# A change to a kernel

A Trainium2 kernel in Tile. Each change is traced through the code before it is run; then its result is given, and at the end why.

## The inputs

From the reference program:

~~~python
D_MODEL = 1024
BATCH = 1
SEQ = 2048
DEPTH = 1
LRU_W = 256
LRU_BLOCKS = 4
LRU_BLOCK_W = LRU_W // LRU_BLOCKS
LRU_C = 8.0
CONV_W = 4
MLSTM_HEADS = 4
MLSTM_HEAD_DIM = 64
MLSTM_W = MLSTM_HEADS * MLSTM_HEAD_DIM
MLSTM_CHUNK = 64
SB_HEADS = 4
SB_HEAD_DIM = 64
SB_W = SB_HEADS * SB_HEAD_DIM
SB_BLOCK = 128
FF = ((8 * D_MODEL // 3 + 255) // 256) * 256
EPS = 1e-6
SPLIT_SIZES = (LRU_W, LRU_W, 2 * MLSTM_W, MLSTM_W, MLSTM_W, MLSTM_HEADS, MLSTM_HEADS,
               SB_W, SB_W, SB_W, D_MODEL, D_MODEL, D_MODEL)
IN_COLS = sum(SPLIT_SIZES)
kernel_name = "hybrid_rglru_mlstm_stickbreaking_block"
_drawn_inputs = setup_inputs
def setup_inputs(seed: int = 0) -> dict:
    key = jax.random.key(seed)
    ks = jax.random.split(key, 24)
    f32 = jnp.float32
    D = D_MODEL
    def nrm(k, shape, fan_in):
        return jax.random.normal(k, shape, f32) * (fan_in ** -0.5)
    a0 = jax.random.uniform(ks[8], (DEPTH, LRU_W), f32, 0.9, 0.999)
    s0 = a0 ** (1.0 / LRU_C)
    lru_lambda = jnp.log(s0) - jnp.log1p(-s0)
    fg_b = (jnp.linspace(3.0, 6.0, MLSTM_HEADS, dtype=f32)[None, :]
            + 0.1 * jax.random.normal(ks[11], (DEPTH, MLSTM_HEADS), f32))
    return {
        "x": jax.random.normal(ks[0], (BATCH, SEQ, D), f32),
        "norm_mix_g": 1.0 + 0.02 * jax.random.normal(ks[1], (DEPTH, D), f32),
        "w_in": nrm(ks[2], (DEPTH, D, IN_COLS), D),
        "conv_lru_w": nrm(ks[3], (DEPTH, CONV_W, LRU_W), CONV_W),
        "lru_wa": nrm(ks[4], (DEPTH, LRU_BLOCKS, LRU_BLOCK_W, LRU_BLOCK_W), LRU_BLOCK_W),
        "lru_ba": 0.02 * jax.random.normal(ks[5], (DEPTH, LRU_W), f32),
        "lru_wx": nrm(ks[6], (DEPTH, LRU_BLOCKS, LRU_BLOCK_W, LRU_BLOCK_W), LRU_BLOCK_W),
        "lru_bx": 0.02 * jax.random.normal(ks[7], (DEPTH, LRU_W), f32),
        "lru_lambda": lru_lambda,
        "conv_mlstm_w": nrm(ks[9], (DEPTH, CONV_W, 2 * MLSTM_W), CONV_W),
        "mlstm_ig_b": 0.1 * jax.random.normal(ks[10], (DEPTH, MLSTM_HEADS), f32),
        "mlstm_fg_b": fg_b,
        "w_out_lru": nrm(ks[12], (DEPTH, LRU_W, D), LRU_W),
        "w_out_mlstm": nrm(ks[13], (DEPTH, MLSTM_W, D), MLSTM_W),
        "w_out_sb": nrm(ks[14], (DEPTH, SB_W, D), SB_W),
        "w_o": nrm(ks[15], (DEPTH, D, D), D),
        "norm_ffn_g": 1.0 + 0.02 * jax.random.normal(ks[16], (DEPTH, D), f32),
        "w_ffn_in": nrm(ks[17], (DEPTH, D, 2 * FF), D),
        "w_ffn_out": nrm(ks[18], (DEPTH, FF, D), FF),
        "final_norm_g": 1.0 + 0.02 * jax.random.normal(ks[19], (D,), f32),
    }
def setup_inputs(seed=0):
    import zlib
    import numpy as np
    out = dict(_drawn_inputs(seed))
    spreads = {}
    factors = {'norm_mix_g': 4.175,
     'lru_ba': 8.0,
     'lru_bx': 8.0,
     'mlstm_ig_b': 134.801,
     'norm_ffn_g': 4.13,
     'final_norm_g': 22.714}
    for name, (base, spread) in spreads.items():
        noise = np.random.default_rng([zlib.crc32(name.encode()), seed]).standard_normal(out[name].shape)
        drawn = base * np.exp(spread * noise) if base else spread * noise
        out[name] = __import__('jax').numpy.asarray(drawn.astype(out[name].dtype))
    for name, factor in factors.items():
        out[name] = (out[name] * factor).astype(out[name].dtype)
    return out
~~~

## The kernel

This version passes the check below. Parts that the changes do not touch are left out, as marked.

~~~python
from contextlib import ExitStack, nullcontext
from functools import partial
import concourse.bass as bass
import concourse.tile as tile
from concourse import mybir
from concourse.masks import make_identity
F32 = mybir.dt.float32
FR = mybir.dt.float32r
F16 = mybir.dt.float16
BF = mybir.dt.bfloat16
I32 = mybir.dt.int32
AF = mybir.ActivationFunctionType
ALU = mybir.AluOpType
PSUM = bass.MemoryType.PSUM
DRAM = bass.MemoryType.DRAM
P = 128
T = 2048
CH = 512
NCH = T // CH
NB = CH // P
KT = 8
FF = 2816
NFT = FF // P
NPAIR = NFT // 2
# ... lines 25 to 27 left out
T3, B11, B21, B22, T1, T2, T4 = range(7)
WCOL = 1056
class Trunk:
    def __init__(self, ctx, tc, ins, out):
        self.ctx, self.tc, self.nc = ctx, tc, tc.nc
        self.I = ins
# ... lines 34 to 38 left out
    def setup(self):
        nc = self.nc
        cp = self.cp = self.pool("const", 1)
        self.ps = self.pool("ps", 1, space=PSUM)
        dr = self.pool("dram", 1, space=DRAM)
# ... lines 44 to 49 left out
        self.nhalf = cp.tile([P, NB], F32, name="nhalf")
        nc.vector.memset(self.nhalf, -0.5)
        self.dR = dr.tile([NCH, P, CH], F32, name="dR")
        self.dQ = dr.tile([2, 2, P, T], F32, name="dQ")
        self.dK = dr.tile([2, 2, P, T], F32, name="dK")
# ... lines 55 to 61 stand in the diff
        self.dA = dr.tile([2, NPAIR, P, 7, 2, CH], F16, name="dA")
        self.dX2 = dr.tile([KT, 2, P, CH], F32, name="dX2")
        self.rs1 = [cp.tile([P, NB], F32, name=f"rs1{c}") for c in range(NCH)]
        self.rs2 = [cp.tile([P, NB], F32, name=f"rs2{c}") for c in range(NCH)]
        nc.scalar.activation(self.rs1[0], self.nhalf, AF.Square)
    def first_constants(self):
        self.g1 = self.cp.tile([P, KT], F32, name="g_mix")
        self.nc.sync.dma_start(self.g1, self.I["g_mix"])
    def constants(self):
        nc, cp = self.nc, self.mp
        def const(name, shape, cp=cp):
            t = cp.tile(shape, F32, name=name)
            nc.sync.dma_start(t, self.I[name])
# ... lines 75 to 83 left out
        nc.sync.dma_start(self.bif, self.I["bif"].to_broadcast([P, 8]))
        self.bd = {}
        for nm in ("wa", "wx"):
            for j in range(2):
                t = self.mp.tile([P, P], F32, name=f"bd{nm}{j}")
                nc.vector.memset(t, 0.0)
                for u in range(2):
                    nc.sync.dma_start(
                        t[64 * u : 64 * u + 64, 64 * u : 64 * u + 64], self.I[nm][2 * j + u]
# ... lines 93 to 117 left out
        V.scalar_tensor_tensor(p, p, 1.0, y, op0=ALU.add, op1=ALU.mult)
        V.tensor_scalar(out, p, 2.0, None, op0=ALU.mult)
    AM = 0.5
    NH = 10
# ... lines 122 to 128 stand in the diff
    RP = "ss"
    MT = "zs"
    WL = 0.0
    WG = 0.0
    phase = "S"
    WH = 0.0
    HL = 0.5
    NA = 0.0
# ... lines 137 to 144 stand in the diff
    def first(self, on):
        return self.tc.high_priority(self.HO) if on else nullcontext()
    def turn(self, key, share):
        n = self.turns.get(key, 0)
        self.turns[key] = n + 1
        return int((n + 1) * share) > int(n * share)
    def hi(self, dst, src, eng):
        nc = self.nc
        if eng == "A":
            nc.scalar.activation(dst, src, AF.Copy)
        elif eng == "V":
# ... lines 156 to 158 left out
    def split(self, hi, lo, src, eng, pool=False):
        self.hi(hi, src, eng)
        (self.nc.gpsimd if pool else self.nc.vector).tensor_tensor(lo, src, hi.bitcast(F32), op=ALU.subtract)
    def weights(self, src, ncol):
# ... lines 163 to 166 left out
        with self.first(self.HP & 1):
            self.nc.sync.dma_start(raw[:, :ncol], src)
            self.split(wh[:, :ncol], wl[:, :ncol], raw[:, :ncol], "P" if self.turn("wh", self.WH if self.phase == "S" else self.WG) else "A",
                       self.turn("wl", self.WL if self.phase == "S" else 0.0))
        return wh, wl
    def dense(self, ps, w, terms, start=True, stop=True):
# ... lines 173 to 179 left out
    def sum_squares(self, pool, xs):
        nc = self.nc
        acc = pool.tile([P, CH], F32, tag="nacc", name="nacc", bufs=1)
        for k in range(KT):
            x = xs(k)
            if k == 0:
                nc.scalar.activation(acc, x, AF.Square)
            else:
                sq = pool.tile([P, CH], F32, tag="h32", name="nsq", bufs=2)
                nc.scalar.activation(sq, x, AF.Square)
                (nc.gpsimd if self.turn("na", self.NA) else nc.vector).tensor_tensor(acc, acc, sq, op=ALU.add)
        return acc
    def rstd(self, pool, acc, tag, bufs, ps="m", copy=True, sqrt=False, ps0=None, rs=None):
        rs = self.rstd_columns(pool, acc, ps0 or ps, sqrt, rs)
        return self.spread(self.diagonals(pool, rs, tag, bufs), pool, tag, bufs, ps, copy)
    def rstd_columns(self, pool, acc, ps0, sqrt=False, rs=None):
        nc, V = self.nc, self.nc.vector
        pss = self.psum(ps0, "pss")
        for b in range(NB):
            nc.tensor.matmul(
                pss[:, b : b + 1], acc[:, b * P : (b + 1) * P], self.ones[:, 0:1], start=True, stop=True
# ... lines 201 to 203 left out
        if sqrt:
            nc.scalar.activation(rs, pss[:, :NB], AF.Sqrt, scale=1.0 / 1024.0, bias=self.eps)
            V.reciprocal(rs, rs)
        else:
            V.tensor_scalar(rs, pss[:, :NB], 1.0 / 1024.0, 1e-6, op0=ALU.mult, op1=ALU.add)
            nc.gpsimd.tensor_tensor(rs, rs, self.nhalf, op=ALU.pow)
        return rs
    def diagonals(self, pool, rs, tag, bufs):
        V = self.nc.vector
        dg = pool.tile([P, NB, P], F32, tag=tag, name="ndg", bufs=bufs)
        for b in range(NB):
            V.tensor_scalar(dg[:, b, :], self.idn, rs[:, b : b + 1], None, op0=ALU.mult)
        return dg
    def spread(self, dg, pool, tag, bufs, ps, copy=False):
        nc = self.nc
        psr = self.psum(ps, "psr")
        for b in range(NB):
            nc.tensor.matmul(psr[:, b * P : (b + 1) * P], self.ones, dg[:, b, :], start=True, stop=True)
        if not copy:
            return psr
        R = pool.tile([P, CH], F32, tag=tag, name="R", bufs=bufs)
        nc.scalar.activation(R, psr, AF.Copy)
        return R
    def make_h(self, pool, src, g, R, dst, ks=range(KT)):
        nc, V = self.nc, self.nc.vector
        hs = []
        for k in ks:
            with self.first(self.HP & 2):
                h32 = pool.tile([P, CH], F32, tag="h32", name="h32", bufs=2)
                V.scalar_tensor_tensor(h32, src(k), g[:, k : k + 1], R, op0=ALU.mult, op1=ALU.mult)
                hh, hl = dst(k)
                self.split(hh, hl, h32, "A", self.turn("hl", self.HL))
            hs.append((hh, hl))
# ... lines 237 to 239 left out
    def x_tile(self, c, k, tag="x", bufs=2):
        x = self.hp.tile([P, CH], F32, tag=tag, name="x", bufs=bufs)
        self.nc.sync.dma_start(x, self.I["xT"][c, k])
        return x
    def h_unscaled(self):
# ... lines 245 to 247 left out
        for k in range(KT):
            if k % 4 == 2:
                self.w0.append(self.weights(self.I["wMV"][k // 4], 1056))
            n = self.NBE
            x = self.ap.tile([P, CH], F32, tag="be" if k < n else "ya", name="x", bufs=n if k < n else 1)
            nc.sync.dma_start(x, self.I["xT"][0, k])
# ... lines 254 to 256 left out
            V.scalar_tensor_tensor(hl, x, g, hh.bitcast(F32), op0=ALU.mult, op1=ALU.subtract)
            xs.append(x)
            hs.append((hh, hl))
        return hs, xs
    def stat(self, c, xs=None):
        p = self.hp
        acc = self.sum_squares(p, lambda k: xs[k] if xs else self.x_tile(c, k))
        R = self.rstd(p, acc, "R", 2, ps="m" if xs else "d", rs=self.rs1[c])
        self.nc.sync.dma_start(self.dR[c], R)
        return R
    def h_of_chunk(self, c):
        p = self.hp
        R = p.tile([P, CH], F32, tag="R", name="R", bufs=2)
        self.nc.sync.dma_start(R, self.dR[c])
        return self.make_h(p, lambda k: self.x_tile(c, k), self.g1, R, lambda k: [p.tile([P, CH], FR, tag="h" + e, name="h" + e, bufs=self.NH) for e in "hl"])
    def S(self, c, hs, at=None):
        nc, V, A = self.nc, self.nc.vector, self.nc.scalar
        I, mp = self.I, self.mp
        st = {}
        R = rs = None
        self.pt = 0
        def psum():
            tag = "d"
            if at and self.pt < self.PT:
                tag = "dzs"[self.pt % 3]
                self.pt += 1
            return self.psum(tag, "psd")
        def scaled(ps):
            if not at:
                return ps
            t = mp.tile([P, CH], F32, tag="cv", name="scl", bufs=1)
            V.tensor_tensor(t, ps, R, op=ALU.mult)
            return t
        def proj(i):
            w = self.weights(I["wS"][i], 1024)
            ps = psum()
            self.dense(ps, w, [(self.wslice(w, k), hs[k]) for k in range(KT)])
            return ps
        def tproj(name, n, per, after=None):
            pss = []
            ws = self.w0 if after else [self.weights(I[name][u], 4 * n) for u in range(2)]
            for b in range(NB):
                ps = psum()
# ... lines 300 to 309 left out
                else:
                    pss.append(ps)
            if after is not None:
                after()
                for b in range(NB):
                    per(b, pss[b])
# ... lines 316 to 319 left out
        def mv(b, ps):
            r = rs[:, b : b + 1] if at else 1.0
            A.activation(vaug[:, b, :, 0:64], ps[:, :256].rearrange("p (h d) -> p h d", h=4), AF.Copy, scale=r)
            V.scalar_tensor_tensor(ifb[:, b, :], ps[:, 256:264], r, self.bif, op0=ALU.mult, op1=ALU.add)
        def first_stat():
            nonlocal R, rs
            R, rs = at()
        tproj("wMV", 264, mv, first_stat if at else None)
        st["vaug"], st["ifb"] = vaug, ifb
        def halo(tag, j, ps):
# ... lines 330 to 334 left out
            if at:
                V.tensor_tensor(x[:, 3:], ps, R, op=ALU.mult)
# ... lines 337 to 429 left out
    def mlstm(self, c, st):
# ... lines 431 to 456 left out
        br = row("sg")
# ... lines 458 to 474 left out
        V.tensor_tensor(Mr, mt[:, 1:], br, op=ALU.subtract)
        dec = row("dec")
        mpv = mt[:, 0:CH].rearrange("p (b t) -> p b t", b=NB)[:, :, 0:1].to_broadcast([4, NB, P])
        V.tensor_tensor(
            dec.rearrange("p (b t) -> p b t", b=NB), mpv, Mr.rearrange("p (b t) -> p b t", b=NB), op=ALU.subtract
        )
        dr = self.dRow[c]
        nc.sync.dma_start(dr[0], Mr)
        nc.sync.dma_start(dr[1], dec)
# ... lines 484 to 491 left out
        nc.sync.dma_start(ex[:, 0 : 4 * CH], dr[0:1].rearrange("o h t -> o (h t)").to_broadcast([P, 4 * CH]))
        for h in range(4):
            us = slice(64 * (h % 2), 64 * (h % 2) + 64)
            ds = slice((4 + h // 2) * CH, (5 + h // 2) * CH)
            nc.sync.dma_start(ex[us, ds], dr[1, h : h + 1, :].to_broadcast([64, CH]))
        V.tensor_scalar(ex[:, 6 * CH :], psg[:, 16:32], -1.0, None, op0=ALU.mult)
        D = ex[:, 0 : 4 * CH].rearrange("p (g t) -> p g t", t=P)
        V.tensor_tensor(
            D, gc.rearrange("p h b -> p (h b)").unsqueeze(2).to_broadcast([P, 16, P]), D, op=ALU.subtract
        )
        nc.gpsimd.affine_select(
            out=D, in_=D, pattern=[[0, 16], [1, P]], compare_op=ALU.is_ge, fill=-1e30, base=0, channel_multiplier=-1
# ... lines 504 to 506 left out
        for p in range(2):
# ... lines 508 to 529 left out
            for b in range(NB):
# ... lines 531 to 535 left out
                states.append(s)
# ... lines 537 to 539 left out
            for u in range(2):
                h = 2 * p + u
                us = slice(64 * u, 64 * u + 64)
                pss = pst("pss")
                for b in range(NB):
                    bs = slice(b * P, (b + 1) * P)
                    PE.matmul(pss[:, bs], k[us, bs], q[us, bs], start=True, stop=True)
                PT = PTs[u]
                V.tensor_tensor(PT, PT, pss.rearrange("p (b t) -> p b t", b=NB), op=ALU.mult)
# ... lines 549 to 564 left out
    def attn(self, c, pairs=(0, 1)):
# ... lines 566 to 568 left out
        for p in pairs:
            y = ap.tile([P, CH], F32, tag="ya", name="ya", bufs=1)
            for u in range(2):
# ... lines 572 to 579 left out
                pav = self.psum("av", "pav")
                for kc in range(c, -1, -1):
# ... lines 582 to 591 left out
                    for i in range(NB):
                        w = (i + 1) * P if top else CH
                        qs = slice(i * P, (i + 1) * P)
                        pz = self.psum("z", "pz")
# ... lines 596 to 602 left out
                        if top:
                            for tl, fill in ((ka, 1.0), (be, 0.0)):
                                nc.gpsimd.affine_select(
                                    out=tl[:, w - P : w], in_=tl[:, w - P : w], pattern=[[-1, P]],
                                    compare_op=ALU.is_ge, fill=fill, base=-1, channel_multiplier=1,
# ... lines 608 to 616 left out
                        at = be
                        eng = nc.gpsimd if self.turn("am", self.AM) else V
                        eng.tensor_tensor(at[:, :w], be[:, :w], cb[:, 1 : w + 1], op=ALU.mult)
                        As.append(at)
                    yield
                    for j in range(NB):
                        i0 = j if top else 0
                        js = slice(j * P, (j + 1) * P)
                        pt = self.psum("s", "pt")
# ... lines 626 to 634 left out
                    yield
# ... lines 636 to 640 left out
        nc, cp = self.nc, self.cp
# ... lines 642 to 654 left out
        nc, V, cp = self.nc, self.nc.vector, self.cp
        ga = cp.tile([P, 1], BF, name="ga" + name, bufs=1)
        self.squares(g, ga, cp.tile([P, KT], mybir.dt.uint8, name="gj" + name))
# ... lines 658 to 664 left out
        return gs, offh
    def squares(self, src, acc, junk):
        with self.nc.allow_low_precision(reason="only the exponent of the sum is used"):
            self.nc.scalar.activation(junk, src, AF.Square, accum_out=acc)
# ... lines 669 to 675 stand in the diff
        V.tensor_scalar(t, ps[:, 0:1].bitcast(I32), 24, None, op0=ALU.logical_shift_right)
        return t
    def power(self, t, off, a=""):
        V, cp = self.nc.vector, self.cp
        n = off.shape[-1]
        e = cp.tile([P, 5], I32, tag=a + "scx", name=a + "scx", bufs=2)[:, :n]
        V.scalar_tensor_tensor(e, self.sgn[:, 5 - max(n, 2) :][:, :n], t, off, op0=ALU.mult, op1=ALU.add)
# ... lines 683 to 692 stand in the diff
    def wforms(self, src, n, off):
        nc, wk, G = self.nc, self.wk, self.nc.gpsimd
        raw = wk.tile([P, 4, n], F32, tag="raw", name="raw", bufs=2)
        nc.sync.dma_start(raw, src)
        yield
        acc = self.cp.tile([P, 1], BF, tag="wacc", name="wacc", bufs=2)
# ... lines 699 to 701 left out
        self.squares(raw.rearrange("p i n -> p (i n)"), acc, junk[:, : 4 * n])
        sm = wk.tile([P, 3, n], F32, tag="sm", name="sm", bufs=1)
        a21, a11, a12, a22 = [raw[:, i] for i in range(4)]
        G.tensor_tensor(sm[:, 0], a21, a22, op=ALU.add)
        G.tensor_tensor(sm[:, 1], sm[:, 0], a11, op=ALU.subtract)
        G.tensor_tensor(sm[:, 2], a12, sm[:, 1], op=ALU.subtract)
        G.tensor_tensor(a21, a11, a21, op=ALU.subtract)
        yield
        yield
        if self.phase == "G" and n == CH:
            yield
            yield
        f = self.power(self.exponent(acc), off() if callable(off) else off)
        m = f.shape[-1] - 1
        yield
        if m == 1:
            for at, x in ((1, raw[:, 1:3]), (S1, sm[:, 0:2]), (0, raw[:, 0:1]), (A22, raw[:, 3:4]), (S4, sm[:, 2:3])):
                k = x.shape[1]
                self.split2(wh[:, at : at + k], wl[:, at : at + k], x, f[:, 0:1])
                yield
        else:
            for i in range(m):
                c = slice(i * P, (i + 1) * P)
                for at, x in ((0, raw), (4, sm)):
                    k = x.shape[1]
                    self.split2(wh[:, at : at + k, c], wl[:, at : at + k, c], x[:, :, c], f[:, i : i + 1])
                    yield
        return (wh, wl), f[:, m : m + 1]
    def wparts(self, src, off):
        gx = self.gx
        raw = gx.tile([P, CH], F32, tag="mraw", name="mraw", bufs=2)
        self.nc.sync.dma_start(raw, src)
        yield
        acc = self.cp.tile([P, 1], BF, tag="macc", name="macc", bufs=1)
        w = gx.tile([P, 2, CH], F16, tag="wm", name="wm", bufs=2)
        self.squares(raw, acc, w[:, 1].bitcast(mybir.dt.uint8)[:, :CH])
        yield
        yield
        yield
        f = self.power(self.exponent(acc, "m"), off(), "m")
        self.split2(w[:, 0], w[:, 1], raw, f[:, 0:1])
        return w, f[:, 1:2]
    def load_item(self, k):
        if k < len(self.items):
            self.work[k] = Work(self.items[k]())
            self.work[k].step()
    def next_weights(self):
        k = self.at
        w = self.work.pop(k).finish()
        self.at = k + 1
        self.load_item(k + 2)
        if k + 1 in self.work:
            self.work[k + 1].step()
        return w
    def fill(self, gen, rate=None):
        w = Work(gen)
        self.fills.append([w, rate, 0.0])
        return w
    hold = False
    def advance(self):
        if self.at in self.work and not self.hold:
            self.work[self.at].step()
        self.fills = [f for f in self.fills if not f[0].done]
        first = True
        for f in self.fills:
            if f[1] is None:
                if first:
                    f[0].step()
# ... lines 770 to 772 left out
            while f[2] >= 1.0:
                f[2] -= 1.0
                f[0].step()
# ... lines 776 to 778 left out
    def product(self, ps, w, i, x, j, n, start):
        mm = self.nc.tensor.matmul
        wh, wl = w
        for k in range(n):
            ks = slice(k * P, (k + 1) * P)
            f = x[k]
            mm(ps, wh[:, i, ks], f[:, j, 0], start=start and k == 0, stop=False, skip_group_check=True)
# ... lines 786 to 793 stand in the diff
        if order is None:
            order = [(0, 0), (0, 1), (1, 0), (1, 1), (2, 0), (2, 1), (3, 0), (4, 0), (4, 1), (5, 0), (6, 0), (3, 1), (6, 1), (5, 1)]
            if len(sides) == 1:
                order = [(i, 0) for i in range(7)]
        for o in order:
            if callable(o):
                o()
                self.advance()
                continue
            step, u = o
            w, x, then = sides[u]
# ... lines 805 to 811 stand in the diff
            self.advance()
    PLACE = {(0, 0): 1, (1, 0): 0, (0, 1): 2, (1, 1): 3}
    def seven(self, q, t, put):
        G = self.nc.gpsimd
        b12, b11, b21, b22 = [q[:, i] for i in range(4)]
        G.tensor_tensor(t, b12, b11, op=ALU.subtract)
        put(B11, b11)
        yield
        put(T1, t)
        G.tensor_tensor(t, b22, t, op=ALU.subtract)
        yield
        put(B21, b21)
        yield
        put(T2, t)
        G.tensor_tensor(t, b21, t, op=ALU.subtract)
        yield
        put(B22, b22)
        yield
        put(T4, t)
        G.tensor_tensor(b12, b22, b12, op=ALU.subtract)
        yield
        put(T3, b12)
        yield
    def inputs(self, src, gs, rs, out, slot, quad, tt, pool, tag):
        V = self.nc.vector
        def load():
            q = quad()
            for (u, j), at in self.PLACE.items():
                self.nc.sync.dma_start(q[:, at], src(u, k + 4 * j))
            return q
        k = 0
        q = load()
# ... lines 844 to 850 stand in the diff
                x = q[:, at]
                V.scalar_tensor_tensor(x, x, gs[:, k + 4 * j : k + 4 * j + 1], R[u], op0=ALU.mult, op1=ALU.mult)
            q0, kk = q, k
            k = kk + 1
            if k < KT // 2:
                q = load()
# ... lines 857 to 864 stand in the diff
        self.squares(aq.rearrange("p i n -> p (i n)"), acc, j.rearrange("p e n -> p (e n)").bitcast(mybir.dt.uint8))
        yield
# ... lines 867 to 872 stand in the diff
            f = pool.tile([P, 2, CH], F16, tag="fs", name="fs", bufs=nf)
            self.split2(f[:, 0], f[:, 1], x, s)
            nc.sync.dma_start(dram[:, i], f)
        yield from self.seven(aq, pool.tile([P, CH], F32, tag="tt", name="tt", bufs=nt), put)
    def scales(self, tp, p0, n, name):
        V, cp = self.nc.vector, self.cp
        tf = cp.tile([P, NPAIR], F32, tag="tf", name="tf", bufs=1)[:, :n]
        V.tensor_copy(tf, tp[:, p0 : p0 + n])
        tm = cp.tile([P, 1], F32, tag="tm", name="tm", bufs=2)
        V.tensor_reduce(tm, tf, axis=mybir.AxisListType.X, op=ALU.max)
        V.tensor_scalar(tf, tf, tm, -70.0, op0=ALU.subtract, op1=ALU.max)
# ... lines 884 to 887 left out
    def y_part(self, cp, br):
        nc, V, gx = self.nc, self.nc.vector, self.gx
        acc = self.cp.tile([P, 4], BF, tag="yacc", name="yacc", bufs=1)
        parts = [(u, k) for u in (1, 0) for k in range(2)]
        def load(u, k):
            c = 2 * cp + u
            y = gx.tile([P, CH], F32, tag="mraw", name="yr", bufs=2)
            nc.sync.dma_start(y, self.dY[2 * br + k, :, c * CH : (c + 1) * CH])
            return y
        for n, (u, k) in enumerate(parts):
            y = load(u, k)
            yield
            j = gx.tile([P, 2, CH], F16, tag="fs", name="yj", bufs=3)
            self.squares(y, acc[:, n : n + 1], j[:, 0].bitcast(mybir.dt.uint8)[:, :CH])
        yield
        yield
        yield
        t = self.exponent(acc, "a")
# ... lines 906 to 909 left out
        o = self.cp.tile([P, 2], F32, tag=f"oy{br}", name=f"oy{br}", bufs=1)
        nc.gpsimd.memset(o[:, 0:1], 202.0)
        V.tensor_scalar(o[:, 1:2], tf, -23.0, None, op0=ALU.add)
        self.offy[br] = o
        yield
        for u, k in parts:
            x = load(u, k)
            yield
# ... lines 918 to 924 stand in the diff
        prev = None
        forms = {}
        self.offy = {}
        def y_load(br, u):
            y = gx.tile([P, 2, 2, CH], F16, tag="yt", name="yt", bufs=3)
            nc.sync.dma_start(y, self.dYs[cp, br, u])
# ... lines 931 to 937 stand in the diff
                y = ys[u]
                mm = nc.tensor.matmul
                mm(ps, wm[:, 0, c], y[:, k, 0], start=k == 0, stop=False)
                mm(ps, wm[:, 0, c], y[:, k, 1], start=False, stop=False)
                mm(ps, wm[:, 1, c], y[:, k, 0], start=False, stop=k == 1)
            a, s = aq[:, self.PLACE[u, j]], sg[u, j]
            V.scalar_tensor_tensor(a if br == 0 else s, ps, inv, s, op0=ALU.mult, op1=ALU.mult)
            if br:
                G.tensor_tensor(a, a, s, op=ALU.add)
        for b in range(13):
            last = prev
            if b in hooks:
                hooks[b](forms)
# ... lines 951 to 961 stand in the diff
                    if step < 3:
                        c[step] = gx.tile([P, CH], F32, tag="cm", name="cm", bufs=6)
                        A.activation(c[step], ps, AF.Copy)
                        return
                    if step < 6:
                        t = c[step - 3]
                        V.tensor_tensor(t, ps, t, op=ALU.add)
                        A.activation(t, t, AF.Sigmoid, scale=inv)
                    else:
                        t = gx.tile([P, CH], F32, tag="cm", name="cg", bufs=6)
# ... lines 972 to 981 stand in the diff
                    ys[1] = y_load(br, 1)
                ys[0] = y_load(br, 0)
                wm.finish()
            else:
                for n in range(4):
                    mix(n, *last)
                    self.advance()
# ... lines 989 to 996 stand in the diff
        f = pool.tile([P, 7, 2, CH], F16, tag=tag, name="mf", bufs=bufs)
        self.nc.sync.dma_start(f, self.dM[cp, p])
        return f
    def project(self, cp, fs):
        nc, V, A, G, gz = self.nc, self.nc.vector, self.nc.scalar, self.nc.gpsimd, self.gz
        facc, xs = {}, {}
        def x_load(q):
            xs[q] = gz.tile([P, 4, CH], F32, tag="xq", name="xq", bufs=2)
            for (u, j), at in self.PLACE.items():
                nc.sync.dma_start(xs[q][:, at], self.I["xT"][2 * cp + u, 2 * q + j])
        def then(step, ps, q, inv, last):
            u, j = [(0, 0), (1, 1), (1, 0), (0, 0), (1, 1), (1, 0), (0, 1)][step]
            x = xs[q][:, self.PLACE[u, j]]
            V.scalar_tensor_tensor(x, ps, inv, x, op0=ALU.mult, op1=ALU.add)
            if last and step >= 3:
                new = u not in facc
                sq = gz.tile([P, CH], F32, tag=f"facc{u}" if new else "u", name="sq", bufs=1 if new else 2)
                A.activation(sq, x, AF.Square)
                if new:
                    facc[u] = sq
                else:
                    G.tensor_tensor(facc[u], facc[u], sq, op=ALU.add)
# ... lines 1019 to 1021 left out
        for q, p0, n in OSTEPS:
# ... lines 1023 to 1025 left out
            self.blocks([(w, fs[p0 : p0 + n], partial(then, q=q, inv=inv, last=p0 + n == KT // 2))], n)
# ... lines 1027 to 1030 left out
    def F1(self, xf, xf1):
        nc, V, A, wk, fc = self.nc, self.nc.vector, self.nc.scalar, self.wk, self.fc
        quads = {}
        def side(cp, up, w, inv):
            c = {}
            if not up:
                quads[cp] = wk.tile([P, 4, CH], F32, tag="qd", name="aq", bufs=2)
            aq = quads[cp]
            def finish(u, j, src):
                a = aq[:, self.PLACE[u, j]]
# ... lines 1041 to 1043 left out
            def then(step, ps):
                if step < 3:
                    c[step] = fc.tile([P, CH], F32, tag="c", name="cm", bufs=5)
                    A.activation(c[step], ps, AF.Copy)
                elif step < 6:
                    t = c[step - 3]
                    V.tensor_tensor(t, ps, t, op=ALU.add)
                    finish(*self.DONE[step], t)
                else:
# ... lines 1053 to 1059 stand in the diff
                if b % 2:
# ... lines 1061 to 1067 stand in the diff
            self.blocks([side(cp, up, *w) for cp in range(2)], 4)
            for cp in range(2 * up):
                forms(i, cp)
        ws = [self.next_weights(), self.next_weights()]
        self.hold = True
        for cp in range(2):
# ... lines 1074 to 1076 left out
            last = forms(NPAIR - 1, cp)
        return last
    def F2(self, cp, opens=None):
        nc, V, A, wk = self.nc, self.nc.vector, self.nc.scalar, self.wk
        fc = None if opens else self.fc
        cks = [2 * cp, 2 * cp + 1]
        xs = []
        def x_load():
            q = len(xs)
            x = (wk if q < 2 else fc).tile([P, 4, CH], F32, tag="qd", name="xf", bufs=2)
            for (u, j), at in self.PLACE.items():
                nc.sync.dma_start(x[:, at], self.dX1[cks[u], 2 * q + j])
            xs.append(x)
        facc = {}
        def norm(u, j, q):
            x = xs[q][:, self.PLACE[u, j]]
            sq = fc.tile([P, CH], F32, tag="u", name="fsq", bufs=3)
            A.activation(sq, x, AF.Square)
            if u in facc:
                V.tensor_tensor(facc[u], facc[u], sq, op=ALU.add)
            else:
                facc[u] = sq
            if cp == 0:
                nc.sync.dma_start(self.dX2[2 * q + j, u], x)
        def then(step, ps, q, inv, last):
            u, j = [(0, 0), (1, 1), (1, 0), (0, 0), (1, 1), (1, 0), (0, 1)][step]
            x = xs[q][:, self.PLACE[u, j]]
            V.scalar_tensor_tensor(x, ps, inv, x, op0=ALU.mult, op1=ALU.add)
            if last and step >= 3:
                norm(u, j, q)
        for gi, (p0, n) in enumerate(FGROUPS):
            last = gi == len(FGROUPS) - 1
            out = []
            for p in range(p0, p0 + n):
                f = self.slot((gi + cp * len(FGROUPS)) % 2)
                nc.sync.dma_start(f, self.dA[cp, p])
                out.append(f)
            for q in range(4):
# ... lines 1115 to 1117 left out
                if opens and gi == 0 and q == 1:
                    fc = opens()
                if len(xs) == q + 1 < 4 and (fc or q == 0):
                    x_load()
                self.blocks([(w, out, partial(then, q=q, inv=inv, last=last))], n)
            if cp == 1 and gi == 1:
                self.finish_first()
        if cp == 0:
            def finish():
                for u in range(2):
                    R = self.rstd(fc, facc[u], "u", 3, copy=False, ps="av", ps0="m")
                    for k in range(KT):
                        x = fc.tile([P, CH], F32, tag="u", name="xo", bufs=3)
                        nc.sync.dma_start(x, self.dX2[k, u])
                        self.write_out(cks[u], k, x, R)
            self.finish_first = finish
        else:
            Rs = [self.rstd(fc, facc[u], "u", 3, copy=False, sqrt=True, ps="dz"[u]) for u in range(2)]
            for u in range(2):
                for k in range(KT):
                    self.write_out(cks[u], k, xs[k // 2][:, self.PLACE[u, k % 2]], Rs[u])
    def write_out(self, c, k, x, R):
        self.nc.vector.scalar_tensor_tensor(x, x, self.g3[:, k : k + 1], R, op0=ALU.mult, op1=ALU.mult)
        self.nc.sync.dma_start(self.out[c, k], x)
    def weight_items(self):
# ... lines 1143 to 1148 stand in the diff
        for cp in range(2):
            for br, i in self.GORDER:
                items.append(partial(self.wforms, I["wG"][3 * i + br], CH, self.offh1))
            for q, p0, n in OSTEPS:
                o = partial(off, self.tpm, cp, p0, n, "oo")
                items.append(partial(self.wforms, I["wO"][q][:, :, p0 * P : (p0 + n) * P], n * P, o))
        for b in [0, 1, 2, 3, 0, 1, 2, 3] + list(range(4, 2 * NPAIR)):
            items.append(partial(self.wforms, I["wF"][b // 2, b % 2], CH, self.offh2))
        for cp in range(2):
            for gi, (p0, n) in enumerate(FGROUPS):
                for q in range(4):
                    o = partial(off, self.tp, cp, p0, n, "of")
                    items.append(partial(self.wforms, I["wP"][4 * gi + q] if n == 4 else I["wPe"][q], n * P, o))
        return items
    def run(self):
        tc, nc, cp = self.tc, self.nc, self.cp
# ... lines 1165 to 1185 left out
        def at():
            R = self.stat(0, xs)
# ... lines 1188 to 1190 left out
            return R, rs
        for c in range(NCH):
            st = self.S(c, hs, at if c == 0 else None)
            for step in self.ORD[c]:
                if step == "m":
                    self.mlstm(c, st)
                elif step == "L":
                    st["lru"]()
                elif step == "l":
                    self.lru(c, st)
                elif step == "S":
                    st["sb"]()
                elif step == "a":
                    for _ in self.attn(c - 1):
                        pass
                elif step == "t" and c < NCH - 1:
# ... lines 1207 to 1212 left out
        def H(k, out, p, quad):
            return self.inputs(
                lambda u, i: self.I["xT"][2 * k + u, i], self.gs1, self.rs1[2 * k : 2 * k + 2], out, lambda: self.slot(0),
                lambda: quad.tile([P, 4, CH], F32, tag="qd", name="hq", bufs=2),
                lambda: p.tile([P, CH], F32, tag="tt", name="ht", bufs=1), p, "u",
# ... lines 1218 to 1221 left out
        for _ in self.attn(1):
            pass
        sx.close()
        sm.close()
        sa.close()
        self.wk = self.ctx.enter_context(pool("wk", "right"))
# ... lines 1228 to 1233 stand in the diff
        self.load_item(1)
        self.NBE = 6
        xf = [[], []]
        def attn(*parts):
            for c, pairs in parts:
                yield from self.attn(c, pairs)
        for k in range(2):
# ... lines 1241 to 1248 stand in the diff
            def early(forms):
                self.fill(self.y_part(k, 1))
                if k == 0:
# ... lines 1252 to 1273 stand in the diff
            e1 = sp.enter_context(pool(f"e1{k}", "right"))
            self.gz = sp.enter_context(pool(f"gz{k}"))
            for tag, n in (("u", 2), ("facc0", 1), ("facc1", 1), ("tt", 1)):
                self.gz.tile([P, CH], F32, tag=tag, name=tag + "_", bufs=n)
            mer.append(self.merged(k, 3, e1, "e1", 1))
            if k == 0:
                hs = []
                f = self.fill(H(1, hs, self.gz, self.wk), 0.9)
            else:
                f = self.fill(self.inputs(
                    lambda u, i: self.dX1[u, i], self.gs2, self.rs2[0:2], xf[0], lambda: self.slot(0),
# ... lines 1285 to 1290 stand in the diff
            se.close()
        self.fl = self.ctx.enter_context(pool("fl"))
        with ExitStack() as sf, ExitStack() as sd:
            self.fc = sf.enter_context(pool("fc"))
            f = self.fill(self.inputs(
                lambda u, i: self.dX1[2 + u, i], self.gs2, self.rs2[2:4], xf[1], lambda: self.slot(1),
                lambda: self.fc.tile([P, 4, CH], F32, tag="q1", name="hq", bufs=1),
                lambda: self.fc.tile([P, CH], F32, tag="tt", name="ht", bufs=1), self.fc, "fs",
            ), 1.3)
            last = self.F1(xf, f)
            def opens():
                last.finish()
                sf.close()
                self.fc = sd.enter_context(pool("fd"))
                return self.fc
            self.F2(0, opens)
            self.F2(1)
class Work:
    def __init__(self, gen):
        self.gen, self.done, self.value = gen, False, None
    def step(self):
        if not self.done:
            try:
                next(self.gen)
            except StopIteration as e:
                self.done, self.value = True, e.value
    def finish(self):
        while not self.done:
            self.step()
        return self.value
# ... lines 1321 to 1323 left out
def _layout(inp):
# ... lines 1325 to 1341 left out
    a["wY"] = wy.reshape(3, 2, P, 4, 256).transpose(3, 2, 0, 1, 4).reshape(4, P, 3, 512)
# ... lines 1343 to 1347 left out
    wm = np.asarray(inp["w_o"])[0].reshape(KT // 2, 2, P, 4, 2, P)
    def piece(p0, n, wo=wo):
        w = wo[p0 : p0 + n].transpose(3, 2, 4, 1, 0, 5).reshape(4, P, 4, n * P)
        return w[:, :, [2, 0, 1, 3]]
    a["wP"] = np.concatenate([piece(p0, n) for p0, n in FGROUPS if n == 4])
    a["wPe"] = piece(*FGROUPS[-1])
    a["wO"] = piece(0, KT // 2, wm)
# ... lines 1355 to 1368 left out
def kernel(**inputs):
    import numpy as np
    import concourse.bacc as bacc
    from concourse.bass_utils import run_bass_kernel_spmd
# ... lines 1373 to 1384 left out
~~~

## The check

Each version is built for the chip and then run in the instruction-level simulator with its race detector on. The run must end, and the outputs must be finite and agree with the reference within bounds. A version can fail by a data race, a semaphore race, a deadlock, NaN or inf, wrong values, a read of memory that it has not written, or a refusal by the build. The simulator fills memory that was never written with NaN and refuses most reads of bytes that still belong to an earlier tile. Tile gives a tile its slot at its first write; tiles of one tag take their slots in the order in which the code first writes them, while other ready work may be reordered; a deadlock over slots is found when the kernel is built. The race detector takes semaphore waits and drains, with what follows from them, as order. Queue order serves between TensorE's matmuls and transposes, except in the row-tile case below; on another engine it does not order a compute instruction's write after an earlier compute instruction's read, whatever the distance. It also counts as data races, when nothing orders them, two engines on one PSUM bank and 32-partition quadrant, reads included; two matmuls from different row tiles of one tiling mode into one bank and quadrant; and two Pool instructions in which different Q7 cores both read or both write the same 16 partitions, the cores being counted from each operand's start partition. A wait on an engine's compute instruction covers its earlier compute instructions. Most reads of SBUF or PSUM bytes last written under another tensor's name are refused, padding included.

## Change 1, to the kernel above

~~~diff
--- before.py
+++ after.py
@@ -55,7 +55,7 @@
         self.dV = dr.tile([T // P, P, 4, P], F32, name="dV")
         self.dY = dr.tile([6, P, T], F32, name="dY")
         self.dYs = dr.tile([2, 3, 2, P, 2, 2, CH], F16, name="dYs")
-        self.dMq = dr.tile([2, 3, P, 4, CH], F32, name="dMq")
+        self.dMq = dr.tile([2, 4, P, 4, CH], F32, name="dMq")
         self.dM = dr.tile([2, KT // 2, P, 7, 2, CH], F16, name="dM")
         self.dX1 = dr.tile([NCH, KT, P, CH], F32, name="dX1")
         self.dRow = dr.tile([NCH, 2, 4, CH], F32, name="dRow")
@@ -122,7 +122,7 @@
     NBE = 7
     ORD = ["mLltS", "mLlatS", "mLltS", "mLlS"]
     PT = 6
-    NP = dict(d=2, m=1, z=2, s=1, q=1, av=1)
+    NP = dict(d=2, m=1, z=1, s=2, q=1, av=1)
     FT = "dzs"
     PA = 1
     RO = 7
@@ -137,8 +137,8 @@
     HP = 0
     HO = None
     def psum(self, tag, name):
-        if tag == "s" and self.phase != "G":
-            tag = "sq"[self.flip]
+        if tag == "z" and self.map != self.PSG:
+            tag = "zq"[self.flip]
             self.flip ^= 1
         return self.ps.tile([P, CH], F32, tag=tag, name=name, bufs=self.NP[tag])
     flip = 0
@@ -669,7 +669,7 @@
     def exponent(self, acc, a=""):
         nc, V = self.nc, self.nc.vector
         n = acc.shape[-1]
-        ps = self.psum("m", "pse")
+        ps = self.psum(self.map["e"], "pse")
         for i in range(n):
             nc.tensor.matmul(ps[:, 0:1], self.ones16, acc[:, i : i + 1], start=i == 0, stop=i == n - 1)
         t = self.cp.tile([P, 1], I32, tag=a + "sce", name=a + "sce", bufs=2)
@@ -683,10 +683,10 @@
         f = cp.tile([P, 5], I32, tag=a + "scf", name=a + "scf", bufs=3 if a == "a" else 4)[:, :n]
         V.tensor_scalar(f, e, 23, None, op0=ALU.logical_shift_left)
         return f.bitcast(F32)
-    def split2(self, hi, lo, x, s=None):
+    def split2(self, hi, lo, x, s=None, eng=None):
         if s is None:
             self.nc.scalar.activation(hi, x, AF.Copy)
-            self.nc.vector.tensor_tensor(lo, x, hi, op=ALU.subtract)
+            (eng or self.nc.vector).tensor_tensor(lo, x, hi, op=ALU.subtract)
         else:
             self.nc.scalar.activation(hi, x, AF.Copy, scale=s)
             self.nc.vector.scalar_tensor_tensor(lo, x, s, hi, op0=ALU.mult, op1=ALU.subtract)
@@ -786,8 +786,10 @@
             mm(ps, wh[:, i, ks], f[:, j, 1], start=False, stop=False, skip_group_check=True)
             mm(ps, wl[:, i, ks], f[:, j, 0], start=False, stop=k == n - 1, skip_group_check=True)
     STEPS = [("p", A11, B11), ("q", S1, T1), ("p", S2, T2), ("r", A12, B21), ("p", S3, T3), ("q", S4, B22), ("p", A22, T4)]
-    PSF = dict(p="d", q="z", r="s")
-    PSG = dict(p="d", q="q", r="m")
+    PSF = dict(p="d", q="z", r="s", e="m")
+    PSG = dict(p="m", q="q", r="d", e="d")
+    PSI = dict(p="d", q="z", r="m", e="m")
+    map = PSF
     DONE = {3: (0, 0), 4: (1, 1), 5: (1, 0), 6: (0, 1)}
     def blocks(self, sides, n, order=None):
         pss = [{} for _ in sides]
@@ -805,7 +807,7 @@
             acc, i, j = self.STEPS[step]
             new = acc not in pss[u]
             if new:
-                pss[u][acc] = self.psum((self.PSG if self.phase == "G" else self.PSF)[acc], "pf" + acc)
+                pss[u][acc] = self.psum(self.map[acc], "pf" + acc)
             ps = pss[u][acc]
             self.product(ps, w, i, x, j, n, new)
             then(step, ps)
@@ -844,7 +846,7 @@
         dg = [self.diagonals(pool, r, tag, 3 if tag == "fs" else 2) for r in rs]
         yield
         yield
-        R = [self.spread(d, pool, tag, 0, "d" if self.phase == "S" else "z") for d in dg]
+        R = [self.spread(d, pool, tag, 0, "d" if self.phase == "S" else "s") for d in dg]
         yield
         for k in range(KT // 2):
             for (u, j), at in self.PLACE.items():
@@ -857,8 +859,13 @@
             yield
             f = slot()
             out.append(f)
-            yield from self.seven(q0, tt(), lambda i, x: self.split2(f[:, i, 0], f[:, i, 1], x))
-    def forms(self, aq, t_out, dram, pool, nt, nf):
+            yield from self.seven(q0, tt(), lambda i, x: self.split2(f[:, i, 0], f[:, i, 1], x, eng=self.nc.gpsimd if i in (B11, B21, B22) else None))
+    def fill_forms(self, key, *args):
+        known = []
+        w = self.fill(self.forms(known, *args))
+        self.formed[key] = w, known
+        return w
+    def forms(self, known, aq, t_out, dram, pool, nt, nf):
         nc, V = self.nc, self.nc.vector
         acc = self.cp.tile([P, 1], BF, tag="aacc", name="aacc", bufs=2)
         j = pool.tile([P, 2, CH], F16, tag="fs", name="fj", bufs=nf)
@@ -867,6 +874,7 @@
         yield
         t = self.exponent(acc, "a")
         V.tensor_copy(t_out, t)
+        known.append(True)
         s = self.power(t, self.off, "a")[:, 0:1]
         yield
         def put(i, x):
@@ -918,7 +926,7 @@
             y = gx.tile([P, 2, CH], F16, tag="fs", name="ys", bufs=3)
             self.split2(y[:, 0], y[:, 1], x, s)
             nc.sync.dma_start(self.dYs[cp, br, u][:, k], y)
-    GORDER = [(br, i) for br in range(3) for i in range(3)] + [(br, 3) for br in range(3)]
+    GORDER = [(0, i) for i in range(4)] + [(br, i) for br in (1, 2) for i in range(3)] + [(1, 3), (2, 3)]
     def gates(self, cp, hs, hooks):
         nc, V, A, G, gx = self.nc, self.nc.vector, self.nc.scalar, self.nc.gpsimd, self.gx
         tpm = self.tpm[cp]
@@ -931,7 +939,7 @@
             return y
         def mix(n, br, i, ys, wm, sg, aq):
             u, j = [(1, 0), (1, 1), (0, 0), (0, 1)][n]
-            ps = self.psum("z" if self.quiet else "m", "py")
+            ps = self.psum("d", "py")
             wm, inv = wm.value
             for k in range(2):
                 c = slice(k * 256 + j * P, k * 256 + j * P + P)
@@ -951,11 +959,11 @@
             if b < 12:
                 br, i = self.GORDER[b]
                 w, inv = self.next_weights()
-                if br == 0 or i < 3:
+                if (br, i) != (2, 3):
                     aq = self.wk.tile([P, 4, CH], F32, tag="qd", name="mq", bufs=2)
                     if br:
                         nc.sync.dma_start(aq, self.dMq[cp, i])
-                wm = self.fill(self.wparts(self.I["wY"][i][:, br], lambda br=br: self.offy[br]))
+                wm = self.fill(self.wparts(self.I["wY"][i][:, br], lambda br=br: self.offy[br]), 0.6)
                 ys = {} if b == 0 else {1: y_load(br, 1)}
                 sg, c = {}, {}
                 def then(step, ps, inv=inv, sg=sg, c=c):
@@ -972,10 +980,10 @@
                         A.activation(t, ps, AF.Sigmoid, scale=inv)
                     sg[self.DONE[step]] = t
                 prev = (br, i, ys, wm, sg, aq)
-                order = [0, 1, 2, 5, 4, 3, 6]
+                order = [1, 0, 3, 2, 5, 4, 6]
                 if last:
                     at = [partial(mix, n, *last) for n in range(4)]
-                    order = [0, at[0], 1, at[1], 2, at[2], 5, at[3], 4, 3, 6]
+                    order = [1, 0, at[0], at[1], 2, 5, at[2], 4, 3, at[3], 6]
                 self.blocks([(w, hs, then)], KT // 2, [(o, 0) if isinstance(o, int) else o for o in order])
                 if b == 0:
                     self.yfirst.finish()
@@ -989,8 +997,8 @@
             if last:
                 br, i, aq0 = last[0], last[1], last[-1]
                 if br == 2:
-                    forms[i] = self.fill(self.forms(aq0, tpm[:, i : i + 1], self.dM[cp, i], gx, 1, 3))
-                elif i < 3:
+                    forms[i] = self.fill_forms(("oo", cp, i), aq0, tpm[:, i : i + 1], self.dM[cp, i], gx, 1, 3)
+                elif (br, i) != (1, 3):
                     nc.sync.dma_start(self.dMq[cp, i], aq0)
         return forms
     def merged(self, cp, p, pool, tag, bufs):
@@ -1053,7 +1061,7 @@
                     finish(*self.DONE[step], ps)
             return w, xf[cp], then
         def forms(i, cp):
-            return self.fill(self.forms(quads[cp], self.tp[cp][:, i : i + 1], self.dA[cp, i], fc, 1, 3))
+            return self.fill_forms(("of", cp, i), quads[cp], self.tp[cp][:, i : i + 1], self.dA[cp, i], fc, 1, 3)
         for cp in range(2):
             for b in range(4):
                 self.blocks([side(cp, b % 2, *self.next_weights())], 4)
@@ -1061,7 +1069,7 @@
                     forms(b // 2, cp)
             if cp == 0:
                 xf1.finish()
-                self.phase = "F"
+                self.map = self.PSF
         for b in range(4, 2 * NPAIR - 2):
             i, up = divmod(b, 2)
             w = self.next_weights()
@@ -1143,6 +1151,10 @@
         I, items, lazy = self.I, [], {}
         def off(tp, cp, p0, n, name):
             key = (name, cp, p0, n)
+            for p in range(p0, p0 + n):
+                work, known = self.formed[name, cp, p]
+                while not known:
+                    work.step()
             if key not in lazy:
                 lazy[key] = self.scales(tp[cp], p0, n, f"{name}{p0}{n}")
             return lazy[key]
@@ -1228,6 +1240,7 @@
         self.phase = "G"
         self.tpm = [cp.tile([P, KT // 2], I32, name=f"tpm{k}", bufs=1) for k in range(2)]
         self.tp = [cp.tile([P, NPAIR], I32, name=f"tp{k}", bufs=1) for k in range(2)]
+        self.formed = {}
         self.items, self.work, self.at, self.fills = self.weight_items(), {}, 0, []
         sg, se, sp = [ExitStack() for _ in range(3)]
         self.load_item(0)
@@ -1241,8 +1254,8 @@
             self.gx = sg.enter_context(pool(f"gx{k}"))
             sq = ExitStack()
             self.ap = sq.enter_context(pool(f"ap{k}"))
-            self.quiet = False
-            at = Work(attn((2, (0, 1)), (3, (0,))) if k == 0 else attn((3, (1,))))
+            self.map = self.PSG
+            at = Work(attn((2 + k, (0, 1))))
             at.finish()
             self.yfirst = self.fill(self.y_part(k, 0), 2.0)
             mer = []
@@ -1252,22 +1265,21 @@
                     ylast.append(self.fill(self.y_part(k, 2)))
             def late(forms):
                 at.finish()
-                self.quiet = True
                 ylast.append(self.fill(self.y_part(k, 2)))
             def sb(forms):
                 ylast[0].finish()
             def merged(forms):
                 at.finish()
-                self.quiet = True
                 sq.close()
                 self.ge = se.enter_context(pool(f"ge{k}", "right"))
+                load(0, forms)
             def load(p, forms):
                 forms[p].finish()
                 mer.append(self.merged(k, p, self.ge, "e", 3))
             ylast = []
-            hooks = {1: early, 6: sb, 9: merged, 10: partial(load, 0), 11: partial(load, 1), 12: partial(load, 2)}
+            hooks = {1: early, 7: sb, 10: merged, 11: partial(load, 1), 12: partial(load, 2)}
             if k:
-                hooks[5] = late
+                hooks[6] = late
             forms = self.gates(k, hs, hooks)
             forms[3].finish()
             sg.close()
@@ -1285,6 +1297,8 @@
                     lambda: self.wk.tile([P, 4, CH], F32, tag="qd", name="hq", bufs=2),
                     lambda: self.gz.tile([P, CH], F32, tag="tt", name="ht", bufs=1), self.gz, "u",
                 ), 0.9)
+            self.map = self.PSI
+            self.phase = "F" if k else "G"
             self.project(k, mer)
             f.finish()
             sp.close()
~~~

### Trace

1. Hunks in order.
 - `dMq` gains a fourth quadrant set per `cp` (DRAM).
 - `NP`: `z` goes 2→1, `s` goes 1→2.
 - `psum`: the alternation with bank `q` moves from `"s"` (phase not G) to `"z"` (map not `PSG`).
 - `exponent` takes its bank from `map["e"]`.
 - `split2` gets `eng`.
 - `PSF`, `PSG`, `PSI` and `map`: tags for p, q, r, e; `blocks` uses `self.map`.
 - `inputs`: spread rows go to `"s"`, and the low halves of B11, B21, B22 go to Pool.
 - `fill_forms`, `known`, `formed`: record when a scale column is written; `off` steps the work until then.
 - `GORDER`, the `aq` condition, the `dMq` store condition, block order, `py` in `"d"`, `wparts` at rate 0.6.
 - Hooks move one block later; attention 2 + k runs whole; `quiet` goes; `PSI` is set before `project`.

2. PSUM total. d2 + m1 + z1 + s2 + q1 + av1 = 8 tiles of 512 fp32, which is 8 banks. The total was 8 before. It fits.

3. Could a moved tag be over-subscribed while S runs? `map = PSF` in the class, so `"z"` alternates z, q (two tiles) and `"s"` has two buffers. In `tproj` with `after`, four tiles stay open under `"dzs"[self.pt % 3]`: d, z, s, d. Capacities are 2, 2, 2, so they fit. Inside `attn` under `PSF`, `pz` and `pt` each have two places. Much of the bodies of `mlstm` and `lru` is left out; what prints shows equal capacity with z and s exchanged.

4. PSUM in the gates under `PSG`: p in m (1), q in q (1), r, e and py in d (2). Take a middle block: `order = [1, 0, at[0], at[1], 2, 5, at[2], 4, 3, at[3], 6]`. Step 1 opens q and step 0 opens p. The py tiles are each consumed by `V.scalar_tensor_tensor(a if br == 0 else s, ps, ...)` right after their matmuls. Step 3 opens r, which `then` reads at once. Exponent tiles are read at once too. No d tile stays open across another's need. Next block's step 1 waits for this block's step 5 reader, already emitted. No cycle.

5. Does the new order break the sums? Step 3 needs `c[0]`, 4 needs `c[1]`, 5 needs `c[2]`. In `[1,0,3,2,5,4,6]` and in the order with mixes, each comes after its source. The p sequence is 0, 2, 4, 6 and q is 1, 5, as before, and `new` gives `start` to step 0 or 1. The values are unchanged.

6. `"cm"` has `bufs=6`. At the start of a block four `sg` tiles of the last one are live. Steps 1 and 0 add two: 6. `at[0]` and `at[1]` free (1,0) and (1,1) before step 2 opens `c[2]`; `at[2]` and `at[3]` free the others before `cg`. It fits exactly.

7. GORDER is b0–3 (0,0..3), b4–6 (1,0..2), b7–9 (2,0..2), b10 (1,3), b11 (2,3). Is every `dMq` load preceded by its store? Mix of block b is emitted in b+1, with the store at its end. (0,0) is stored at the end of b1 and loaded at b4. (0,3) is stored at the end of b4, in index 3 of the enlarged tile, and loaded at b10. (1,0) is stored at the end of b5 and loaded at b7; (1,2) at the end of b7, loaded at b9. (1,3) is neither stored nor needed: at b11 `(br, i) != (2, 3)` is false, so `aq` is still b10's tile. `elif (br, i) != (1, 3)` agrees. Tile tracks the DRAM dependency.

8. `"qd"` has two slots. At b9 the load of (2,2) waits for (2,0), whose forms are filled at the end of b8. Those forms read only their own `aq0`, and `load(0)` finishes them at the top of b10, before the mix of (2,2). At b10 the load of (1,3) waits for (2,1); its forms finish in hook 11, before the mix of (1,3). No instruction freeing a slot depends on the waiting load.

9. Is `wm.value` ready in `mix`? `wparts` has four yields, so five steps. At 0.6, a block of 11 advances gives six steps (allowing for rounding, the fifth comes by about the ninth advance). Block 0 has only seven advances, four steps, but `wm.finish()` follows `self.yfirst.finish()`, so `offy[0]` exists. Block 11 also has 11 advances before b12. Closed.

10. `offy[1]` at b4: `y_part(k, 1)` is filled at b1 and gets 33 advances of unrated steps through b3. The old order used br 1 at b3, so there is more time now. For br 2, hook 7 runs `ylast[0].finish()` before the `y_load` at b7, and `late` at b6 has filled it when k = 1. Attention chunks: k=0 computes 2, k=1 computes 3 before the gates; parts (0,1) need chunks 0 and 1, which are made earlier.

11. Does `off` look up a missing key? The first wO item is loaded at b10, stepped at b11's `next_weights`, then by advances; `off` comes at about the second advance of b11. Forms 0–2 are registered by the end of b10; form 3 only at b12. `OSTEPS` is left out. The old version reached `off` in b11 too with form 3's column unwritten, so a first group covering p=3 would have read an unwritten column in the passing kernel; the first group therefore ends by 3. `while not known: work.step()` ends, because `known.append(True)` follows the write of `t_out`; the generator stepped is another than the running one, so no re-entry. For `"of"`, pairs are registered throughout F1 before the wP items need them.

12. Held rows: `spread` into `"s"` twice fills both buffers until the generator ends. In `project` and early F1 the map is `PSI`, whose tags are d, z/q and m; no `"s"`. `xf1.finish()` precedes `self.map = self.PSF`, where r takes `"s"`. In `k=1`, `f.finish()` of k=0 has freed s before attention uses it. F2's last `ps="dz"[u]`: z alternates, so column and spread tiles get different banks.

13. In PSF two sides open d twice, z then q, and s twice; flips alternate strictly, so both q accumulators get different banks. PSI with m shared by r and e: both are short-lived.

14. Pool operand: `(eng or self.nc.vector).tensor_tensor(lo, x, hi, ...)` with x in `q[:, at]`, hi and lo in `f`, all SBUF, all from partition 0. The Trainium skill's ban on Pool touching PSUM is not met, and every core keeps its own 16 partitions. ScalarE writes `hi` first and Tile adds the waits. Names: `T3, B11, B21, B22...` match the `i` of `put`. The arithmetic is the same subtraction.

15. `quiet` has no printed reader after the hunk; an unseen one cannot be judged.

16. Weighing: no printed line gives a fault. The riskiest new access is the `scales` read of `tp[:, p0:p0+n]` now that forms come a block later; `while not known: work.step()` closes it. The remaining doubt lies in long-held z tiles in unseen `mlstm`/`lru` lines. The forecast is a pass.

Verdict before the run: it passes the check (chance of passing: 80 in 100).

### Result

The version passed the check. It also gave the right result on a Trainium2 chip.

## Why change 1 passed

A near version read memory that it had not written, or went out of bounds:

~~~text
RuntimeError: Attempt to read data for sbuf tensor tpm0_6349 (id: 1086) accessed memory that's partially uninitialized
~~~

From that version to this one (the hunks that bear on the fault; 2 others are left out):

~~~diff
--- before.py
+++ after.py
@@ -861,5 +861,10 @@
             out.append(f)
             yield from self.seven(q0, tt(), lambda i, x: self.split2(f[:, i, 0], f[:, i, 1], x, eng=self.nc.gpsimd if i in (B11, B21, B22) else None))
-    def forms(self, aq, t_out, dram, pool, nt, nf):
+    def fill_forms(self, key, *args):
+        known = []
+        w = self.fill(self.forms(known, *args))
+        self.formed[key] = w, known
+        return w
+    def forms(self, known, aq, t_out, dram, pool, nt, nf):
         nc, V = self.nc, self.nc.vector
         acc = self.cp.tile([P, 1], BF, tag="aacc", name="aacc", bufs=2)
@@ -870,4 +875,5 @@
         t = self.exponent(acc, "a")
         V.tensor_copy(t_out, t)
+        known.append(True)
         s = self.power(t, self.off, "a")[:, 0:1]
         yield
@@ -992,5 +998,5 @@
                 br, i, aq0 = last[0], last[1], last[-1]
                 if br == 2:
-                    forms[i] = self.fill(self.forms(aq0, tpm[:, i : i + 1], self.dM[cp, i], gx, 1, 3))
+                    forms[i] = self.fill_forms(("oo", cp, i), aq0, tpm[:, i : i + 1], self.dM[cp, i], gx, 1, 3)
                 elif (br, i) != (1, 3):
                     nc.sync.dma_start(self.dMq[cp, i], aq0)
@@ -1056,5 +1062,5 @@
             return w, xf[cp], then
         def forms(i, cp):
-            return self.fill(self.forms(quads[cp], self.tp[cp][:, i : i + 1], self.dA[cp, i], fc, 1, 3))
+            return self.fill_forms(("of", cp, i), quads[cp], self.tp[cp][:, i : i + 1], self.dA[cp, i], fc, 1, 3)
         for cp in range(2):
             for b in range(4):
@@ -1146,4 +1152,8 @@
         def off(tp, cp, p0, n, name):
             key = (name, cp, p0, n)
+            for p in range(p0, p0 + n):
+                work, known = self.formed[name, cp, p]
+                while not known:
+                    work.step()
             if key not in lazy:
                 lazy[key] = self.scales(tp[cp], p0, n, f"{name}{p0}{n}")
@@ -1231,4 +1241,5 @@
         self.tpm = [cp.tile([P, KT // 2], I32, name=f"tpm{k}", bufs=1) for k in range(2)]
         self.tp = [cp.tile([P, NPAIR], I32, name=f"tp{k}", bufs=1) for k in range(2)]
+        self.formed = {}
         self.items, self.work, self.at, self.fills = self.weight_items(), {}, 0, []
         sg, se, sp = [ExitStack() for _ in range(3)]
~~~

The place most easily broken is the read of the scale columns. With the new `GORDER` and hooks, the forms that write a `tpm` column through `V.tensor_copy(t_out, t)` run as stepped fills, while `off` in `weight_items` is called from a weight item's own generator. `scales` then reads `tp[:, p0 : p0 + n]` with `V.tensor_copy(tf, ...)`. Nothing in `off` of the near version ties the two, so the reading instruction can be emitted before the writing one exists, and Tile then has no earlier write to order it after.

In this version `off` looks up `self.formed[name, cp, p]` for each `p` of the group and runs `while not known: work.step()`. `known.append(True)` stands directly after the write of `t_out`, so every column read has its writer emitted first.

The near version lacks `known`, `formed` and that loop, and its message names `tpm0` as "partially uninitialized": some columns written, others not, which is a `scales` read that came too early. Two hunks of the repair are left out as not bearing on the fault; of the printed ones, the loop is the one that guarantees the order. The rule comes from the code and the message.

The trace in hindsight. The forecast was right, and step 11 decided it: it closes the early read with `while not known: work.step()` and notes that the append follows the write.

Step 1's "Hooks move one block later" holds for `sb`, `merged` and `late` only: `early` stays at 1, and the loads of 0, 1 and 2 stay at blocks 10, 11 and 12. In step 10, the `(0, 1)` passed to `attn` is its `pairs`, not chunks; it is `y_part(0, ...)` that reads chunks 0 and 1.

Step 9 holds: 11 advances at 0.6 make 6.6, so six steps, and five are needed. Step 11's timing of "about the second advance of b11" follows from the printed yields of `wforms` unless the first group's `n` is `CH`, which adds two. Its claim about the first `OSTEPS` group is inferred, since `OSTEPS` is left out; the near run shows only that some `tpm0` columns were unwritten at a read.

Steps 3 and 16 leave the tiles in `mlstm` and `lru` open; the pass settles that no slot deadlock came of them in the build and no race in the simulator, and the right chip result agrees.

To carry over. When a change reorders generators that are stepped as fills, check for each lazily made read that the step emitting its write has run by then or is forced first, as the loop on `known` in `off` does here for the scale columns.
